# A change to a kernel

A Trainium2 kernel in raw Bass. Each change is traced through the code before it is run; then its result is given, and at the end why.

## The inputs

From the reference program:

~~~python
D_MODEL = 1024
BATCH = 1
SEQ = 256
DEPTH = 2
GRID_W = 64
CTX_LEN = 256
D_MIX = D_MODEL
HEAD_DIM = 64
CONV_CH = D_MIX // 4
CONV_K = 3
ATT_HEADS = D_MIX // 2 // HEAD_DIM
ATT_KV_HEADS = 2
ATT_GROUP = ATT_HEADS // ATT_KV_HEADS
WINDOW = 128
BLOCK = 128
GLA_HEADS = D_MIX // 4 // HEAD_DIM
GLA_DK = HEAD_DIM
GLA_DV = HEAD_DIM
GLA_RANK = 16
GLA_NORMALIZER = 16.0
GLA_CHUNK = 32
D_FF = ((8 * D_MODEL + 3 * 256 - 1) // (3 * 256)) * 256
N_MOD = 6
ROPE_BASE = 10000.0
EPS = 1e-6
COL_SIZES = (CONV_CH, CONV_CH, CONV_CH,
             ATT_HEADS * HEAD_DIM, ATT_KV_HEADS * HEAD_DIM, ATT_KV_HEADS * HEAD_DIM,
             GLA_HEADS * GLA_DK, GLA_HEADS * GLA_DK, GLA_HEADS * GLA_DV, GLA_HEADS * GLA_DV,
             2 * GLA_RANK)
N_IN = sum(COL_SIZES)
COL_SPLITS = tuple(int(v) for v in np.cumsum(COL_SIZES)[:-1])
N_MEM = 256
MLSTM_HEADS = 4
MLSTM_HEAD_DIM = D_MODEL // 16
MLSTM_WIDTH = MLSTM_HEADS * MLSTM_HEAD_DIM
MLSTM_CHUNK = 64
MLSTM_CONV = 4
def setup_inputs(seed=0):
    out = dict(first_inputs(seed))
    for name, value in second_inputs(seed + 1).items():
        if name != "x":
            out[name + "_2"] = value
    return out
def setup_inputs(seed=0):
    import zlib
    import numpy as np
    out = dict(_drawn_inputs(seed))
    spreads = {}
    factors = {'attn_sink': 3.886,
     'gla_norm_g': 3.989,
     'mlstm_b_i_2': 51.435,
     'conf_ln_b_2': 3.094,
     'norm_xattn_w_2': 3.54,
     'norm_final_w_2': 8.481,
     'mlstm_norm_w_2': 3.621}
    for name, (base, spread) in spreads.items():
        noise = np.random.default_rng([zlib.crc32(name.encode()), seed]).standard_normal(out[name].shape)
        drawn = base * np.exp(spread * noise) if base else spread * noise
        out[name] = __import__('jax').numpy.asarray(drawn.astype(out[name].dtype))
    for name, factor in factors.items():
        out[name] = (out[name] * factor).astype(out[name].dtype)
    return out
~~~

## The kernel

This version passes the check below. Parts that the changes do not touch are left out, as marked.

~~~python
from contextlib import ExitStack
import numpy as np
import concourse.bass as bass
from concourse import mybir
F32 = mybir.dt.float32
F32R = mybir.dt.float32r
U8 = mybir.dt.uint8
ALU = mybir.AluOpType
ACT = mybir.ActivationFunctionType
AX = mybir.AxisListType
P = 128
D = 1024
KT = D // P
T = 256
TT = T // P
EPS = 1e-6
DEPTH = 2
FF = 2816
FT = FF // P
# ... lines 20 to 26 left out
MOD_PIECES = 6 * D // 256
# ... lines 28 to 33 left out
    at, n = {}, 0
# ... lines 35 to 43 left out
        at[name, 0] = (n, n + width)
# ... lines 45 to 47 left out
CONST = {}
N_CONST = 0
for _name, _w in (("mean", P), ("pair", 2), ("ident", P), ("head_mean", P), ("tri", P), ("tri_r", P), ("ones", P),
# ... lines 51 to 64 left out
def split_place(s):
    kinds = stream_kinds()
    at = [n for n, kind in enumerate(kinds) if kind == "split"]
    return at[s] if s < len(at) else s - len(at) + len(kinds)
def build(nc, A, y_out):
    with ExitStack() as ctx:
        place = {"at": -(-nc.sbuf_base // 32) * 32}
        def sb(name, shape, dt=F32, over=None):
            n = int(np.prod(shape[1:])) * (1 if dt == U8 else 4)
            at = place[over] if over else place["at"]
            if not over:
                place[name] = at
# ... lines 77 to 87 stand in the diff
        ring = sb("ring", [P, SLOTS, PIECE])
        ring_lo = sb("ring_lo", [P, SLOTS, PIECE], F32R, over="ring")
        ring_hi = sb("ring_hi", [P, SPLITS, PIECE], F32R)
        cst = sb("cst", [P, N_CONST])
        vec = sb("vec", [P, N_VEC])
        lvl_mask = sb("lvl_mask", [P, LEVELS, P], U8)
        gate_w = sb("gate_w", [64, DEPTH, 256])
        modT = sb("modT", [P, DEPTH, 48, 2])
        a1 = sb("a1", [P, DEPTH, 2, KT, 2])
        c_in = sb("c_in", [P, KT * 2])
        c_mat = sb("c_mat", [P, KT, 32])
        rows_a = sb("rows_a", [P, 16, 256], over="a_hi")
        sc = sb("sc", [P, 96])
        overflow = sb("overflow", [P, 1], mybir.dt.int32)
        assert place["at"] <= nc.sbuf_usable_end
        psum = ctx.enter_context(nc.psum_tensor("psum", [P, 8, 512], F32))
        bank = [psum[:, i, :] for i in range(8)]
        Zt = Z[:, :].rearrange("p (f n) -> p f n", n=2 * T)
        hflat = hT[:, :, :].rearrange("p a b -> p (a b)")
        mixflat = mixT[:, :, :].rearrange("p a b -> p (a b)")
        def const(name, lo=0, hi=None):
            a, b = CONST[name]
            return cst[:, a + lo:(b if hi is None else a + hi)]
# ... lines 111 to 114 left out
        def sem(name):
            if name not in sems:
                sems[name] = ctx.enter_context(nc.semaphore(name))
            return sems[name]
        def await_next(e, name, n=1):
            k = seen[e.engine, name] = seen.get((e.engine, name), 0) + n
            e.wait_ge(sem(name), k)
# ... lines 122 to 125 left out
        def link(e, ins):
            name = f"own_{str(e.engine).split('.')[-1]}"
            ins.then_inc(sem(name), 1)
            await_next(e, name)
# ... lines 130 to 136 left out
        stream = {"n": 0, "s": 0, "release": False}
        splits, wanted = {}, {}
        LOOP = 2 * FFN_PIECES
        def piece_slot(pe, it=0):
            n, s = stream["n"], stream["s"]
            stream["n"] += 1
            stream["s"] += 1
            pe.wait_ge(sem("piece_split"), s + 1 + it * LOOP)
            return ring_hi[:, s % SPLITS, :], ring_lo[:, n % SLOTS, :]
# ... lines 146 to 150 left out
        def split_ahead(e, who, more=1, it=0, upto=None):
            wanted[who] = wanted.get(who, AHEAD) + more
            end = wanted[who] if upto is None else min(wanted[who], upto)
            for s in range(splits.get(who, 0), end):
                n = split_place(s)
                raw, hi, lo = ring[:, n % SLOTS, :], ring_hi[:, s % SPLITS, :], ring_lo[:, n % SLOTS, :]
                if who == "act":
# ... lines 158 to 160 left out
                    e.activation(hi, raw, ACT.Copy).then_inc(sem("piece_rounded"), 1)
# ... lines 162 to 165 left out
        def mm(pe, *args, last_of=None, **kw):
            ins = pe.matmul(*args, **kw)
            if last_of:
                ins.then_inc(sem(last_of), 1)
            elif stream["release"]:
                ins.then_inc(sem("piece_used"), 1)
                stream["release"] = False
            return ins
# ... lines 174 to 177 left out
        def pe_products(pe, groups, ready, who=None, late=None, at=range(4), inside=lambda k: None, before=lambda g: None):
# ... lines 179 to 181 left out
            def term(g, k):
# ... lines 183 to 185 left out
                for i, (w, a) in enumerate(((hi, 0), (hi, 1), (lo, 0))):
                    last = k == len(terms) - 1 and i == 2
                    mm(pe, bank[at[g % 4]][:, 0:n], stationary(w, a), moving(w, a), start=k == 0 and i == 0, stop=last,
                       last_of=f"product_in_{whose(g, who)}" if last else None)
# ... lines 190 to 212 left out
        def take_products(e, me, groups, who=None, between=lambda g: None, upto=None, at=range(4)):
            for g, (_, rows_, n, evs, held) in enumerate(groups):
# ... lines 215 to 221 left out
                for ev in evs:
                    if ev[0] == "copy":
                        _, out, scale, a, b = ev
# ... lines 225 to 245 left out
        def h(part, k, a, b):
            return (h_lo if part else a_hi)[:, k, a:b]
        def mix(part, k, a, b):
            return (mix_lo if part else a_hi)[:, k, a:b]
        def copy(out, n, scale=1.0):
            return [("copy", out, scale, 0, n)]
        def feature_major(outs, a, b, scale=1.0, rows_=P):
# ... lines 253 to 258 left out
        def token_major(outs, first=0, lo=0, n=256, held="new"):
# ... lines 260 to 267 left out
        def pe_norm(pe, n0, n1):
            for k in range(KT):
                await_next(pe, "squared")
                mm(pe, bank[0][:, n0:n1], const("mean"), hT[:, k, n0:n1], start=k == 0, stop=k == KT - 1,
                   last_of="mean_square" if k == KT - 1 else None)
        def pe_mean(pe, b, tiles, n0, n1, last_of="mean_square"):
            sq = base(pe, "squared")
            for k in tiles:
# ... lines 276 to 279 left out
                mm(pe, bank[b][:, n0:n1], const("mean"), hT[:, k, n0:n1], start=k == tiles[0], stop=k == tiles[-1],
                   last_of=last_of if k == tiles[-1] else None)
            advance(pe, "squared", KT)
        def act_square(act, k, n0, n1, gains=None):
# ... lines 284 to 312 left out
        def act_rms(act, b, n0, n1):
# ... lines 314 to 316 left out
            act.activation(rs, rs, ACT.Exp, scale=-0.5).then_inc(sem("inverse_rms"), 1)
# ... lines 318 to 353 left out
        def dve_later_half(dve, segment, first):
            def step(g):
                if first <= g < first + KT:
                    dve_norm_tile(dve, [segment], g - first)
                if first < g <= first + KT:
                    dve_rest_tile(dve, [segment], g - first - 1, "late_split")
            return step
        rs_last = hT[:, 0, T:2 * T]
        def pe_last_norm(pe, pre):
            for k in range(KT):
                if k % 2 == 0:
                    pe.wait_ge(sem("last_squared"), 4 * (pre == "o") + k // 2 + 1)
                mm(pe, bank[2][:, 0:T], const("mean"), hT[:, k, 0:T], start=k == 0, stop=k == KT - 1,
                   last_of="last_mean" if k == KT - 1 else None)
        def act_last_norm(act, pre):
            act.preload_act_table_set("natural_log")
            for b in range(4):
                act.wait_ge(sem(pre + "_x_added"), N_EXP * 4 + b + 1)
                act.activation(hT[:, 2 * b:2 * b + 2, 0:T], xT[:, 2 * b:2 * b + 2, 0:T], ACT.Square)\
# ... lines 373 to 375 left out
            act.activation(rs_last, rs_last, ACT.Exp, scale=-0.5).then_inc(sem("last_root"), 1)
        def dve_last_norm(dve, pre):
            dve.wait_ge(sem("last_root"), 1 + (pre == "o"))
            for k in range(KT):
                ins = dve.scalar_tensor_tensor(hT[:, k, 0:T], xT[:, k, 0:T], v("final2", 0, k, k + 1), rs_last,
                                               ALU.mult, ALU.mult)
                if k % 4 == 3:
                    ins.then_inc(sem("y_ready"), 1)
        def act_split_mix(act, tiles, n):
            for k in tiles:
                act.activation(a_hi[:, k, 0:n], mixT[:, k, 0:n], ACT.Copy).then_inc(sem("mix_rounded"), 1)
        def dve_split_mix(dve, tiles, n):
            for k in tiles:
                await_next(dve, "mix_rounded")
# ... lines 390 to 409 stand in the diff
            for k in range(KT):
                await_next(pe, ready)
                for f in range(2):
                    for half in range(2):
# ... lines 414 to 420 stand in the diff
                between(f)
            for q in range(2 * FT):
                half, f = divmod(q, FT)
                if q % 4 == 0:
                    w = piece_slot(pe, )
# ... lines 426 to 435 stand in the diff
            act.preload_act_table_set("silu_and_others")
            for f in range(FT + 1):
                if f < FT:
# ... lines 439 to 450 stand in the diff
                split_ahead(act, "act")
                if j in (FT // 4 + 1, FT // 2 - 1):
                    half = int(j > FT // 4 + 1)
                    for q in range(4 * half, 4 * half + 4):
                        act.wait_ge(sem("down_added"), run * 8 + q + 1)
                        act_square(act, q, off, off + T, gains)
        def dve_ffn(dve, run, off, gains, upto=4, n1=None, between=lambda f: None):
            n1 = off + T if n1 is None else n1
# ... lines 459 to 471 stand in the diff
                if j == FT // 4 + 1:
                    for k in range(1, 4):
                        dve_sum_squares(dve, k, off, n1, k + 1 == upto)
# ... lines 475 to 480 stand in the diff
                    dve.scalar_tensor_tensor(x, ps, gains(q), x, ALU.mult, ALU.add).then_inc(sem("down_added"), 1)
            for k in range(4, upto):
                dve_sum_squares(dve, k, off, n1, k + 1 == upto)
            advance(dve, "squared", KT)
        BUF, TURN, MIX = 3, 2, 3
        def s_buf(pair, i, e):
            b = 2 * (i % BUF) + e
            return hflat[:, b * 514:(b + 1) * 514] if pair["sinks"] else hT[:, b, 0:T]
        def pt_buf(pair, j, e):
            b = 2 * (j % 2) + e
# ... lines 491 to 495 left out
        def pe_attention(pe, pairs, between=lambda i: None):
# ... lines 497 to 499 left out
            for i in range(n + MIX):
                if i < n:
# ... lines 502 to 506 left out
                    for j in range(len(p["scores"][0])):
                        for e in range(2):
                            l, r, m = p["scores"][e][j]
                            last = j == len(p["scores"][0]) - 1
                            mm(pe, bank[(6 if p["apart"] else 0) + e][:, 0:m], l, r, start=j == 0, stop=last,
                               last_of=("decays_in" if p["apart"] else "scores") if last else None)
                    if i >= 1 and p["apart"]:
                        pe.wait_ge(sem("scores_read"), s_rd + 2 * i)
                    for e in range(2 if p["apart"] else 0):
                        l, r = p["apart"][e]
                        mm(pe, bank[e][:, 0:p["nk"]], l, r, start=True, stop=True, last_of="scores")
# ... lines 518 to 546 left out
        def act_attention(act, pairs, between=lambda i: None):
            n = len(pairs)
            nm, td, mx, sk = (base(act, x) for x in ("neg_max", "turned", "mixed", "sink_put"))
            for i in range(n + MIX):
                if i < n:
# ... lines 552 to 555 left out
                    for e in range(2):
                        neg = cols(i, NEG_MAX)[:, e:e + 1]
                        if p["apart"]:
                            s = s_buf(p, i, e)[:, 0:p["nk"]]
                            act.activation(s, s, ACT.Exp, bias=neg).then_inc(sem("exps"), 1)
# ... lines 561 to 670 left out
        lr_ones = Zt[0:64, 17, :]
        def lrT(d):
            return Zt[32 * d:32 * d + 16, 17, :]
        def pe_mod_piece(pe, m):
# ... lines 675 to 677 left out
            for k in range(KT):
                q = slice(k % 4 * 32, k % 4 * 32 + 32)
                mm(pe, bank[6 + m % 2][q, 0:256], c_mat[:, k, :], w[:, k * 256:(k + 1) * 256], start=k < 4, stop=k >= 4,
                   last_of="mod_sums" if k == KT - 1 else None)
            stream["release"] = True
# ... lines 683 to 688 left out
        def act_mod_rows(act, m):
            act.wait_ge(sem("mod_sums"), m + 1)
            act.activation(mod_row(m), bank[6 + m % 2][:, 0:256], ACT.Copy).then_inc(sem("mod_rows"), 1)
        def pe_mod_columns(pe, ms):
            pe.wait_ge(sem("mod_rows"), ms.stop)
            for m in ms:
                for j in range(2):
                    mm(pe, bank[7][:, 256 + 4 * m + 2 * j:258 + 4 * m + 2 * j], mod_row(m)[:, j * P:(j + 1) * P],
                       const("pair"), start=True, stop=True, last_of="mod_columns" if m == ms.stop - 1 and j == 1 else None)
        def dve_mod_take(dve, first, n):
            layer, p = divmod(first, MOD_PIECES)
            link(dve, dve.tensor_tensor(modT[:, layer, 2 * p:2 * (p + n), :],
# ... lines 701 to 707 stand in the diff
                    ins = dve.scalar_tensor_tensor(a1[:, layer, i, :, :], modT[:, layer, lo:lo + 8, :], 1.0,
                                                   v(name, layer).unsqueeze(2).to_broadcast([P, KT, 2]),
                                                   ALU.add, ALU.mult)
                    link(dve, ins)
        IN_HEADS = (range(EARLY, EARLY + 12), range(MOD_PIECES + EARLY, MOD_PIECES + EARLY + 4))
        IN_LEVELS = (range(IN_HEADS[0].stop, MOD_PIECES + EARLY), range(IN_HEADS[1].stop, 2 * MOD_PIECES))
        def pe_first(pe):
# ... lines 715 to 723 left out
        def act_first(act):
            act.wait_ge(sem("c_in"), 16)
            act.wait_ge(sem("c_cleared"), 1)
            act.activation(c_mat[:, :, 0:2], c_in[:, :].rearrange("p (k s) -> p k s", s=2), ACT.Silu)\
# ... lines 728 to 777 left out
        def act_in_steps(act, layer):
            def step(g):
                if g in (GATES_IN + 1, GATES_IN + 2):
                    act_log_sigmoid(act, Z[:, 1024 * (g - GATES_IN - 1):1024 * (g - GATES_IN)])
                if g == TURNS + 1:
                    await_next(act, "values_turned")
                    act.activation(tok[:, :].rearrange("p (t n) -> p t n", t=4)[:, :, 0:P],
                                   bank[7].rearrange("p (t n) -> p t n", t=4), ACT.Copy).then_inc(sem("values_taken"), 1)
# ... lines 786 to 822 left out
        HALVES = (slice(0, HD), slice(HD, P))
        def b1_pairs(layer):
            pairs = []
            for s in range(2 if layer == 0 else 1):
                for t in range(4):
                    for q in range(TT):
# ... lines 829 to 836 left out
                        pairs.append(dict(apart=None, nk=nk, mask=mask, init=sinks, sinks=sinks,
# ... lines 838 to 840 left out
                            place=[(r, slice(0, P)) for r in HALVES], out=mixT[:, 2 + t, at]))
# ... lines 842 to 851 left out
        gO = psum[:, 0:2, :].rearrange("p b (u c n) -> p c (b u) n", u=2, c=2)
# ... lines 853 to 857 left out
        def pe_gla_gates(pe, layer):
            for t in range(4):
                for d in range(2):
                    ps = bank[4 + 2 * d + t // 2][:, (t % 2) * 256:(t % 2 + 1) * 256]
                    at = slice(32 * d, 32 * d + 17)
                    mm(pe, ps, lr_ones[at, t * P:(t + 1) * P], gate_w[at, layer, :], start=True, stop=True,
                       last_of="gates" if t % 2 else None)
# ... lines 865 to 891 left out
        def dve_gla_logs(dve):
            for g, t_abs in gate_halves:
                link(dve, dve.tensor_scalar(g, g, 0.0, 1.0 / 16, ALU.min, ALU.mult))
            for g, t_abs in gate_halves:
                await_next(dve, "log1p")
                dve.scalar_tensor_tensor(g, t_abs, -1.0 / 16, g, ALU.mult, ALU.add).then_inc(sem("log_gates"), 1)
# ... lines 898 to 942 left out
        def act_gla_levels(act, layer):
            n = 2 * T if layer == 0 else T
            for l in range(LEVELS):
                for d in range(2):
                    await_next(act, "level_decay")
                    e = gE[d][:, :, 0:n]
                    act.activation(e, e, ACT.Exp).then_inc(sem("level_exp"), 1)
# ... lines 950 to 955 left out
                if l in (3, 4):
                    d = l - 3
                    act.activation(gQ[:, d, :, 0:n], gB[d][:, :, 0:n], ACT.Exp).then_inc(sem("query_exp"), 1)
# ... lines 959 to 966 left out
        def dve_gla_levels(dve, layer):
# ... lines 968 to 1018 left out
            first, end = batch(layer)
            await_next(dve, "mod_columns", len(IN_LEVELS[layer]) // 2 + 1)
            if layer == 0:
                dve_mod_take(dve, first, MOD_PIECES - first)
                first = MOD_PIECES
# ... lines 1024 to 1028 left out
        def pe_gla_out(pe, layer):
# ... lines 1030 to 1044 left out
            def step(b):
                await_next(pe, "keys_copied")
                for j in (2 * b, 2 * b + 1):
                    t = STEPS[j][1]
                    for c in range(2):
                        mm(pe, kv(j)[:, c * P:(c + 1) * P], gKt[:, j, c * P:(c + 1) * P],
                           tok[:, t * 384 + P + c * P:t * 384 + P + (c + 1) * P], start=True, stop=True,
                           last_of="state_step" if j % 2 and c == 1 else None)
# ... lines 1053 to 1061 left out
            first = base(pe, "state_first")
            own = base(pe, "state")
            uses = [(i, d) for i in range(3) for d in range(2) if ORDER[d][i + 1] in outs]
            for i, d in uses:
                t = ORDER[d][i + 1]
                if i == 0:
                    pe.wait_ge(sem("state_first"), first + d + 1)
                else:
                    pe.wait_ge(sem("state"), own + 2 * (i - 1) + d + 1)
                for c in range(2):
                    for r in range(2):
                        rr = slice(r * HD, (r + 1) * HD)
                        last = (i, d) == uses[-1] and c == 1 and r == 1
# ... lines 1075 to 1078 left out
        def act_gla_out(act, layer):
            split_ahead(act, "act", 0)
            for b in range(3):
                await_next(act, "keys_turned")
                act.activation(gKt[:, 2 * b:2 * b + 2, :].rearrange("p j n -> p (j n)"), bank[4 + b][:, :], ACT.Copy)\
                   .then_inc(sem("keys_copied"), 1)
            for d in range(2):
                await_next(act, "state_step")
                act.activation(gS[:, state(d, 0), :, :].rearrange("p c n -> p (c n)"), kv(2 * d), ACT.Copy)\
                   .then_inc(sem("state_first"), 1)
            advance(act, "state_step", 1)
        def dve_gla_out(dve, layer):
            n = 2 * T if layer == 0 else T
            def step(d, i):
                t = ORDER[d][i]
                j = STEPS.index((d, t))
                for c in range(2):
                    ins = dve.scalar_tensor_tensor(gS[:, state(d, i), c, :], gS[:, state(d, i - 1), c, :],
                                                   gD[:, d, t, c:c + 1], kv(j)[:, c * P:(c + 1) * P], ALU.mult, ALU.add)
                link(dve, ins)
                dve.nop().then_inc(sem("state"), 1)
# ... lines 1100 to 1105 left out
            split_ahead(dve, "dve", 1)
            await_next(dve, "state_step")
            for d in range(2):
                step(d, 2)
            dve_split_mix(dve, range(2, 6), n)
        gSq = hflat[:, 0:1024].rearrange("p (c n) -> p c n", c=2)
        gR = hflat[:, 1024:2048].rearrange("p (c n) -> p c n", c=2)
# ... lines 1113 to 1121 stand in the diff
            n = 2 * T if layer == 0 else T
# ... lines 1123 to 1147 stand in the diff
            res = []
            for d in range(KT):
                c = d % per_piece
                w_ = per_piece * P
                terms = [((lambda w, _, k=k, c=c: w[:, k * w_ + c * P:k * w_ + (c + 1) * P]),
                          (lambda _, p, k=k: mix(p, k, 0, n))) for k in tiles]
                evs = [("resid", xT[:, d, s * T:(s + 1) * T], gains(d, s), s * T, (s + 1) * T) for s in range(n // T)]
                res.append((terms, P, n, evs, "new" if c == 0 else "same"))
            return res
        UP = mixT[:, 0:5, :].rearrange("p a b -> p (a b)")[:, 0:4 * 259].rearrange("p (c n) -> p c n", c=4)
# ... lines 1158 to 1161 left out
        BH = Z[:, 18 * 512:18 * 512 + 1536].rearrange("p (h n) -> p h n", h=4)
# ... lines 1163 to 1174 left out
        def z2(i):
            return Zt[:, i, 0:T]
        def b2_groups(layer):
            g = feature_major([z2(8), z2(9)], 0, T)
            g += feature_major([z2(6), z2(7)], 0, T)
# ... lines 1180 to 1201 left out
        def pe_mixer(pe, layer):
            def step(g):
                if g == CONV:
                    w = whole_slot(pe)
                    pe.wait_ge(sem("shifted"), 256 * (layer + 1))
                    for c in range(2):
                        for m in range(8):
                            for q in range(4):
                                at = ((c * 4 + q) * 8 + m) * 32
                                mm(pe, bank[5][32 * q:32 * q + 32, c * T:(c + 1) * T], w[:, at:at + 32],
                                   CPS[:, c, q, 4 * m:4 * m + T], start=m == 0, stop=m == 7,
                                   last_of="conv_sums" if m == 7 and q == 3 else None)
# ... lines 1214 to 1219 left out
                if g == MEANS:
                    await_next(pe, "conv_out", 2)
                    for c in range(2):
                        mm(pe, bank[6][:, 0:T], const("mean"), z2(6 + c), start=c == 0, stop=c == 1,
                           last_of="ln_mean" if c == 1 else None)
                if g == VARS:
                    for c in range(2):
                        await_next(pe, "ln_squared")
                        mm(pe, bank[7][:, 0:T], const("mean"), z2(8 + c), start=c == 0, stop=c == 1,
                           last_of="ln_var" if c == 1 else None)
            return step
        def act_mixer(act, layer):
            def step(g):
# ... lines 1233 to 1241 left out
                if g == MEANS + 1:
                    for c in range(2):
                        await_next(act, "ln_centred")
                        act.activation(z2(8 + c), z2(6 + c), ACT.Square).then_inc(sem("ln_squared"), 1)
                if g == VARS:
                    await_next(act, "ln_var")
                    link(act, act.activation(rms2(0), bank[7][:, 0:T], ACT.Ln, bias=EPS, scale=4.0))
                    act.activation(rms2(0), rms2(0), ACT.Exp, scale=-0.5).then_inc(sem("ln_rms"), 1)
# ... lines 1250 to 1318 left out
        def dve_decay_columns(dve, j):
# ... lines 1320 to 1322 left out
            both = cst[:, CONST["ones"][0]:CONST["strict"][1]]
# ... lines 1324 to 1332 left out
        def fox_pairs():
            pairs = []
            for c in range(4):
                for q in range(TT):
                    nk, at = (q + 1) * P, slice(q * P, (q + 1) * P)
                    pairs.append(dict(apart=None, nk=nk, mask=causal(q), init=[3 * NEG] * 2, sinks=None,
# ... lines 1339 to 1341 left out
                        place=[(r, slice(0, P)) for r in HALVES], out=mixT[:, 4 + c, at]))
            return pairs
        def mlstm_pairs():
            pairs = []
            for c in range(2):
                for q in range(TT):
                    nk, at = (q + 1) * P, slice(q * P, (q + 1) * P)
                    pairs.append(dict(nk=nk, mask=causal(q), init=[FC[:, q, 2 * c + e:2 * c + e + 1] for e in range(2)],
# ... lines 1350 to 1352 left out
                        place=[(r, slice(0, P)) for r in HALVES], out=Zt[:, 6 + c, at]))
# ... lines 1354 to 1366 left out
        def dve_mix_step(dve, layer):
            def step(i):
                if i in (2, 3):
                    dve_split_mix(dve, (i,), T)
                c = (i - 7) // 2
                if i % 2 == 1 and 0 <= c < 4:
                    dve_split_mix(dve, (4 + c,), T)
# ... lines 1374 to 1401 stand in the diff
            for j in range(2):
                g += feature_major([z2(2 * j), z2(2 * j + 1)], 0, T, float(P) ** -0.5)
            for j in range(2):
                g += feature_major([z2(4 + 2 * j), z2(5 + 2 * j)], T, 2 * T)
            for j in range(2):
                g += token_major([tok[:, t * 768 + 256 * j:t * 768 + 256 * (j + 1)] for t in range(2)], 2)
            return g
        def x_pairs():
            return [dict(apart=None, nk=T, mask=const("masks", 128, 384), init=[3 * NEG] * 2, sinks=None,
                         scores=[[(Zt[:, h, q * P:(q + 1) * P], z2(4 + h), T)] for q in range(TT)],
                         v=[[tok[:, t * 768 + h * P:t * 768 + (h + 1) * P] for t in range(2)]] * 2,
                         place=[(slice(0, P), slice(q * P, (q + 1) * P)) for q in range(TT)],
                         out=mixT[:, h, 0:T]) for h in range(4)]
# ... lines 1415 to 1418 left out
        CMP = mixT[:, 0, 0:128].rearrange("p (t i j) -> p t i j", t=2, i=N_EXP)
        EQ = mixT[:, 1, 0:16].rearrange("p (t e) -> p t e", t=2)
# ... lines 1421 to 1423 left out
        y_e = Z[:, 7680:8704]
        silu_b = [Z[:, 8704 + i * 256:8960 + i * 256] for i in range(2)]
        hid_tok = [Z[:, 9216 + i * 256:9472 + i * 256] for i in range(2)]
        place_w = [Z[:, 9728 + i * 256:9984 + i * 256] for i in range(2)]
        select_w = Z[:, 10240:10496].rearrange("p (t n) -> p t n", t=2)
        select = Zr[:, 10496:11008].rearrange("p (t u n) -> p t u n", t=2, u=2)
        g_part = [a_hi[:, 4 * i:4 * i + 4, :].rearrange("p a b -> p (a b)") for i in range(2)]
        g_sums = [psum[:, 6:8, :].rearrange("p a b -> p (a b)"), psum[:, 0:2, :].rearrange("p a b -> p (a b)")]
        def hid_e(f, part):
            return Zr[:, (2 * f + part) * P:(2 * f + part + 1) * P]
# ... lines 1434 to 1475 left out
        def act_router(act):
            await_next(act, "logits_below_max")
            act.activation(EX[:, :, :], EX[:, :, :], ACT.Exp).then_inc(sem("logits_exp"), 1)
# ... lines 1479 to 1484 left out
        def pe_router(pe):
# ... lines 1486 to 1493 left out
            for b, last in ((1, "tri"), (2, "ones")):
                mm(pe, bank[b][:, 0:N_EXP], const("ones"), RK[:, 0, :], start=True, stop=False)
                mm(pe, bank[b][:, 0:N_EXP], const(last), RK[:, 1, :], start=False, stop=True,
                   last_of="choice_counts" if b == 2 else None)
# ... lines 1498 to 1514 left out
        def pe_gather(pe, pre, r, pair):
            pe.wait_ge(sem(pre + "_selected"), r + 1)
            for k in range(KT if pair else 0):
# ... lines 1518 to 1520 left out
                for t in range(2):
                    mm(pe, g_sums[k // 4][:, k % 4 * T:(k % 4 + 1) * T], g_tok[2 + t][:, k * P:(k + 1) * P],
                       select[:, t, :, :].rearrange("p u n -> p (u n)"), start=False, stop=t == 1,
                       last_of=pre + "_gathered" if k % 4 == 3 and t == 1 else None)
# ... lines 1525 to 1527 left out
        def act_gather(act, pre, r, i, pair):
# ... lines 1529 to 1534 left out
            act.activation(place_w[i], bank[3][:, 0:T], ACT.Copy).then_inc(sem(pre + "_gates_placed"), 1)
# ... lines 1536 to 1598 left out
        def act_expert(act, pre, r, i, it, pair):
# ... lines 1600 to 1615 left out
            for j in range(PAIRS):
                if j:
                    split_ahead(act, "act", it=it)
                if j == PAIRS // 2 + 1:
                    act.wait_ge(sem(pre + "_down"), r * 2 + 1)
                    act.activation(y_e[:, 0:512], bank[4], ACT.Copy).then_inc(sem(pre + "_y_copied"), 1)
                    act_gather(act, pre, r + 1, 1 - i, pair + 1 if i == 1 else None)
            act.wait_ge(sem(pre + "_down"), r * 2 + 2)
            act.activation(y_e[:, 512:1024], bank[5], ACT.Copy).then_inc(sem(pre + "_y_copied"), 1)
# ... lines 1625 to 1666 left out
        def act_experts(act, pre, first):
            n0, w0 = splits["act"], wanted["act"]
            for _ in range(2):
                act.nop().then_inc(sem(pre + "_y_copied"), 1)
# ... lines 1671 to 1703 left out
        def act_two_norms(act):
# ... lines 1705 to 1707 left out
            act.activation(rs_two, rs_two, ACT.Exp, scale=-0.5).then_inc(sem("inverse_rms"), 1)
# ... lines 1709 to 1723 left out
        def act_mem_root(act, f):
            if f == MEM_SQUARES:
                act.wait_ge(sem("mem_in"), 16)
            if MEM_SQUARES <= f < MEM_SQUARES + KT:
                k = f - MEM_SQUARES
                act.activation(hT[:, k, T:2 * T], xT[:, k, T:2 * T], ACT.Square).then_inc(sem("mem_squared"), 1)
            if f == MEM_ROOT:
                act.wait_ge(sem("mem_mean"), 1)
                link(act, act.activation(rs_mem, bank[4][:, 0:T], ACT.Ln, bias=EPS))
                act.activation(rs_mem, rs_mem, ACT.Exp, scale=-0.5).then_inc(sem("mem_root"), 1)
                act.preload_act_table_set("silu_and_others")
        def dve_mem_norm(dve, f):
# ... lines 1736 to 1747 left out
            for k in (2 * k, 2 * k + 1) if 0 <= k < KT // 2 else ():
                dve.tensor_tensor(xT[:, k, T:2 * T], xT[:, k, T:2 * T], rs_mem, ALU.mult).then_inc(sem("mem_normed"), 1)
# ... lines 1750 to 1765 left out
        def _(sp):
# ... lines 1767 to 1771 left out
            for n in range(2 * SLOTS):
                if n == 2:
                    sp.dma_start(xT[:, :, 0:T], A["xT"]).then_inc(sem("x_in"), 16)
                    sp.dma_start(xT[:, :, T:2 * T], A["ctxT"]).then_inc(sem("x_in"), 16)
# ... lines 1776 to 1780 left out
                if n == EARLY:
                    sp.dma_start(cst[:, N_FIRST:N_CONST], A["constants"][:, N_FIRST:N_CONST]).then_inc(sem("rest_in"), 16)
                    sp.dma_start(Z[:, 0:LEVELS * P], A["level_masks"]).then_inc(sem("rest_in"), 16)
# ... lines 1784 to 1801 left out
            for half in range(2):
                sp.wait_ge(sem("y_ready"), half + 1)
                tiles = slice(4 * half, 4 * half + 4)
                sp.dma_start(y_out[:, tiles, :], hT[:, tiles, 0:T]).then_inc(sem("y_stored"), 16)
# ... lines 1806 to 1860 left out
        def _(act):
# ... lines 1862 to 1890 left out
            for layer in range(DEPTH):
# ... lines 1892 to 1918 left out
                else:
# ... lines 1920 to 1928 left out
                    act.nop()
        @block.vector
        def _(dve):
            for layer in range(DEPTH):
                n = 2 * T if layer == 0 else T
                if layer == 0:
                    dve_first(dve)
                await_next(dve, "inverse_rms")
                if layer == 0:
                    dve_apply(dve, [b1_segment(0, 0, 0), b1_segment(0, 0, 1)])
                else:
                    dve_apply(dve, [b1_segment(1, 0, 0)])
# ... lines 1941 to 1947 stand in the diff
                phase_end(dve)
                dve_attention(dve, b1_pairs(layer))
                phase_end(dve)
                dve_gla_levels(dve, layer)
                dve_gla_out(dve, layer)
                dve_gla_norm(dve, layer)
                total = dve_sum_residual(n)
                take_products(dve, "dve", out_groups(range(KT), n, gate_gain(layer, 0), 2), "dve", lambda g: total(dve, g),
# ... lines 1956 to 2007 left out
        def _(pool):
            for layer in range(DEPTH):
                pool_sinks(pool, b1_pairs(layer), layer * B1_PHASES // DEPTH + 1)
            pool.dma_start(xT[:, :, T:2 * T], A["memT"]).then_inc(sem("mem_in"), 16)
# ... lines 2012 to 2039 left out
    after = np.where(r[None, :] >= r[:, None], 0.0, NEG)
# ... lines 2041 to 2148 left out
        stream=np.concatenate(pieces, 0), xT=turned(i["x"][0]), ctxT=turned(i["ctx"][0]), memT=turned(i["mem_2"][0]),
# ... lines 2150 to 2159 left out
~~~

## The check

Each version is built for the chip and then run in the instruction-level simulator with its race detector on. The run must end, and the outputs must be finite and agree with the reference within bounds. A version can fail by a data race, a semaphore race, a deadlock, NaN or inf, wrong values, a read of memory that it has not written, or a refusal by the build. The simulator fills memory that was never written with NaN and refuses most reads of bytes that still belong to an earlier tile. The race detector takes semaphore waits and drains, with what follows from them, as order. Queue order serves between TensorE's matmuls and transposes, except in the row-tile case below; on another engine it does not order a compute instruction's write after an earlier compute instruction's read, whatever the distance. It also counts as data races, when nothing orders them, two engines on one PSUM bank and 32-partition quadrant, reads included; two matmuls from different row tiles of one tiling mode into one bank and quadrant; and two Pool instructions in which different Q7 cores both read or both write the same 16 partitions, the cores being counted from each operand's start partition. A wait on an engine's compute instruction covers its earlier compute instructions. Most reads of SBUF or PSUM bytes last written under another tensor's name are refused, padding included.

## Change 1, to the kernel above

~~~diff
--- before.py
+++ after.py
@@ -77,11 +77,12 @@
                 place["at"] += -(-n // 32) * 32
             return nc.alloc_sbuf_tensor_at(name, shape, dt, offset=at)
         xT = sb("xT", [P, KT, 2 * T])
-        hT = sb("hT", [P, KT, 2 * T])
-        h_lo = sb("h_lo", [P, KT, 2 * T], F32R, over="hT")
+        h_parts = sb("h_parts", [P, 2, KT, 2 * T], F32R)
+        a_hi, h_lo = h_parts[:, 0], h_parts[:, 1]
+        place["a_hi"], place["h_lo"] = place["h_parts"], place["h_parts"] + KT * 2 * T * 4
+        hT = sb("hT", [P, KT, 2 * T], over="h_lo")
         mixT = sb("mixT", [P, KT, 2 * T])
         mix_lo = sb("mix_lo", [P, KT, 2 * T], F32R, over="mixT")
-        a_hi = sb("a_hi", [P, KT, 2 * T], F32R)
         Z = sb("Z", [P, FT * 2 * T])
         Zr = sb("Zr", [P, FT * 2 * T], F32R, over="Z")
         tok = sb("tok", [P, 4 * 384])
@@ -390,20 +391,30 @@
                 dve.tensor_tensor(mix_lo[:, k, 0:n], mixT[:, k, 0:n], a_hi[:, k, 0:n].bitcast(F32),
                                   ALU.subtract).then_inc(sem("mix_split"), 1)
         THREE = ((0, 0), (0, 1), (1, 0))
+        def hid_parts(f):
+            return Zr[:, f * 2 * T:(f + 1) * 2 * T]
         def hid(f, part, of=None):
             at = f * 2 * T + part * T
             return (Zr if of is None else of)[:, at:at + T]
         def ups(run):
             return bank[4:8] if run == 1 else bank[0:4]
+        def up_parts(run, f):
+            first = (4 if run == 1 else 0) + 2 * (f % 2)
+            x = psum[:, first:first + 2, :].rearrange("p b (u n) -> p b u n", u=2)
+            return x[:, :, 0, :], x[:, :, 1, :]
+        def up_sums(f):
+            return mixT[:, 2 + f % 2, :].rearrange("p (b n) -> p b n", b=2)
+        def up_rests(f):
+            return mixT[:, 4 + f % 2, :].rearrange("p (b n) -> p b n", b=2)
+        APART = FT - 2
         def downs(run, half):
             return bank[0:4] if (run == 1) != (half == 1) else bank[4:8]
         def pe_ffn(pe, run, off=0, ready="h_split", between=lambda f: None):
             def up(w, f, half, k):
-                for i, (wp, ap) in enumerate(THREE):
-                    last = k == KT - 1 and i == 2
-                    mm(pe, ups(run)[2 * (f % 2) + half][:, 0:T], w[wp][:, k * 256 + half * P:k * 256 + (half + 1) * P],
-                       h(ap, k, off, off + T), start=k == 0 and i == 0, stop=last,
-                       last_of="up" if last and half else None)
+                out, at, last = ups(run)[2 * (f % 2) + half], slice(k * 256 + half * P, k * 256 + (half + 1) * P), k == KT - 1
+                mm(pe, out, w[0][:, at], h_parts[:, :, k, off:off + T], start=k == 0, stop=False)
+                mm(pe, out[:, 0:T], w[1][:, at], h(0, k, off, off + T), start=False, stop=last,
+                   last_of="up" if last and half else None)
                 if k == KT - 1 and half:
                     stream["release"] = True
             w = [piece_slot(pe), piece_slot(pe)]
@@ -414,7 +425,7 @@
                         up(w[f], f, half, k)
             for f in range(2, FT):
                 w = piece_slot(pe)
-                pe.wait_ge(sem("hidden_full"), run * FT + f - 1)
+                pe.wait_ge(sem("up_summed"), run * FT + f - 1)
                 for half in range(2):
                     for k in range(KT):
                         up(w, f, half, k)
@@ -426,10 +437,16 @@
                 if half == 0:
                     pe.wait_ge(sem("hidden"), run * FT + f + 1)
                 for d in range(4):
+                    out, at = downs(run, half)[d], slice((q % 4) * 512 + d * P, (q % 4) * 512 + (d + 1) * P)
+                    if f < APART:
+                        mm(pe, out, w[0][:, at], hid_parts(f), start=f == 0, stop=False,
+                           last_of="down_rest" if f == APART - 1 else None)
+                        mm(pe, out[:, 0:T], w[1][:, at], hid(f, 0), start=False, stop=False)
+                        continue
                     for i, (wp, ap) in enumerate(THREE):
                         last = f == FT - 1 and i == 2
-                        mm(pe, downs(run, half)[d][:, 0:T], w[wp][:, (q % 4) * 512 + d * P:(q % 4) * 512 + (d + 1) * P],
-                           hid(f, ap), start=f == 0 and i == 0, stop=last, last_of="down" if last else None)
+                        mm(pe, out[:, 0:T], w[wp][:, at], hid(f, ap), start=False, stop=last,
+                           last_of="down" if last else None)
                 if q % 4 == 3:
                     stream["release"] = True
         def act_ffn(act, run, off, gains=None, between=lambda f: None):
@@ -439,12 +456,14 @@
                     split_ahead(act, "act")
                     act.wait_ge(sem("up"), run * FT + f + 1)
                     if f >= 2:
-                        act.wait_ge(sem("hidden_full"), run * FT + f - 1)
-                    act.activation(mixT[:, f % 2, 0:T], ups(run)[2 * (f % 2)][:, 0:T], ACT.Silu)\
-                       .then_inc(sem("silu"), 1)
+                        act.wait_ge(sem("up_summed"), run * FT + f - 1)
+                    act.activation(up_rests(f), up_parts(run, f)[1], ACT.Copy).then_inc(sem("up_rest"), 1)
                 if f >= 1:
                     act.wait_ge(sem("hidden_full"), run * FT + f)
                     act.activation(hid(f - 1, 0), hid(f - 1, 1, Z), ACT.Copy).then_inc(sem("hidden_rounded"), 1)
+                if f < FT:
+                    act.wait_ge(sem("up_summed"), run * FT + f + 1)
+                    act.activation(mixT[:, f % 2, 0:T], up_sums(f)[:, 0, :], ACT.Silu).then_inc(sem("silu"), 1)
                 between(f)
             act.preload_act_table_set("natural_log")
             for j in range(FT // 2):
@@ -459,13 +478,16 @@
             for f in range(FT + 1):
                 if f < FT:
                     split_ahead(dve, "dve")
-                    dve.wait_ge(sem("silu"), run * FT + f + 1)
-                    dve.tensor_tensor(hid(f, 1, Z), mixT[:, f % 2, 0:T], ups(run)[2 * (f % 2) + 1][:, 0:T], ALU.mult)\
-                       .then_inc(sem("hidden_full"), 1)
+                    dve.wait_ge(sem("up_rest"), run * FT + f + 1)
+                    dve.tensor_tensor(up_sums(f), up_parts(run, f)[0], up_rests(f), ALU.add)                       .then_inc(sem("up_summed"), 1)
                 if f >= 1:
                     dve.wait_ge(sem("hidden_rounded"), run * FT + f)
                     dve.tensor_tensor(hid(f - 1, 1), hid(f - 1, 1, Z), hid(f - 1, 0).bitcast(F32), ALU.subtract)\
                        .then_inc(sem("hidden"), 1)
+                if f < FT:
+                    dve.wait_ge(sem("silu"), run * FT + f + 1)
+                    dve.tensor_tensor(hid(f, 1, Z), mixT[:, f % 2, 0:T], up_sums(f)[:, 1, :], ALU.mult)\
+                       .then_inc(sem("hidden_full"), 1)
                 between(f)
             for j in range(FT // 2):
                 split_ahead(dve, "dve")
@@ -475,6 +497,11 @@
                 if j not in (FT // 4, FT // 2 - 1):
                     continue
                 half = int(j > FT // 4)
+                for q in range(4 * half, 4 * half + 4):
+                    dve.wait_ge(sem("down_rest"), run * 8 + q + 1)
+                    rest, x = downs(run, half)[q % 4][:, T:2 * T], xT[:, q, off:off + T]
+                    ins = dve.scalar_tensor_tensor(x, rest, gains(q), x, ALU.mult, ALU.add)
+                link(dve, ins)
                 for q in range(4 * half, 4 * half + 4):
                     dve.wait_ge(sem("down"), run * 8 + q + 1)
                     ps, x = downs(run, half)[q % 4][:, 0:T], xT[:, q, off:off + T]
@@ -701,7 +728,6 @@
                                         bank[7][:, 256 + 4 * first:256 + 4 * (first + n)].rearrange("p (j s) -> p j s", s=2),
                                         v("b_mod", layer, 2 * p, 2 * (p + n)).unsqueeze(2).to_broadcast([P, 2 * n, 2]),
                                         ALU.add))
-            dve.nop().then_inc(sem("mod_taken"), 1)
             for i, name in ((0, "norm1"), (1, "norm2")):
                 lo = 8 + 24 * i
                 if 2 * p <= lo < 2 * (p + n):
@@ -1113,9 +1139,9 @@
         def pe_head_means(pe, layer):
             n = 2 * T if layer == 0 else T
             for c in range(2):
-                await_next(pe, "gla_squared")
+                await_next(pe, "head_squared")
                 mm(pe, bank[5 + c][:, 0:n], const("head_mean"), gSq[:, c, 0:n], start=True, stop=True,
-                   last_of="gla_mean_square")
+                   last_of="head_mean_square")
         def by_tile(x, n):
             return x[:, 0:n].rearrange("p (t n) -> p t n", n=P)
         def act_gla_norm(act, layer):
@@ -1123,25 +1149,25 @@
             act.preload_act_table_set("natural_log")
             await_next(act, "gla_sum")
             for c in range(2):
-                act.activation(by_tile(gSq[:, c, :], n), gO[:, c, 0:n // P, :], ACT.Square).then_inc(sem("gla_squared"), 1)
+                act.activation(by_tile(gSq[:, c, :], n), gO[:, c, 0:n // P, :], ACT.Square).then_inc(sem("head_squared"), 1)
             for c in range(2):
-                await_next(act, "gla_mean_square")
+                await_next(act, "head_mean_square")
                 ins = act.activation(gR[:, c, 0:n], bank[5 + c][:, 0:n], ACT.Ln, bias=EPS)
             link(act, ins)
             for c in range(2):
-                act.activation(gR[:, c, 0:n], gR[:, c, 0:n], ACT.Exp, scale=-0.5).then_inc(sem("gla_rms"), 1)
+                act.activation(gR[:, c, 0:n], gR[:, c, 0:n], ACT.Exp, scale=-0.5).then_inc(sem("head_rms"), 1)
             for c in range(2):
-                await_next(act, "gla_normed")
+                await_next(act, "head_normed")
                 act_split_mix(act, (6 + c,), n)
         def dve_gla_norm(dve, layer):
             n = 2 * T if layer == 0 else T
             for c in range(2):
-                await_next(dve, "gla_rms")
+                await_next(dve, "head_rms")
                 link(dve, dve.scalar_tensor_tensor(by_tile(gR[:, c, :], n), by_tile(gR[:, c, :], n), v("gla_g", layer),
                                                    gO[:, c, 0:n // P, :], ALU.mult, ALU.mult))
                 dve.tensor_tensor(mixT[:, 6 + c, 0:n], gR[:, c, 0:n], Zt[:, 15 + c, 0:n], ALU.mult)\
-                   .then_inc(sem("gla_normed"), 1)
-            await_next(dve, "gla_normed", 2)
+                   .then_inc(sem("head_normed"), 1)
+            await_next(dve, "head_normed", 2)
             dve_split_mix(dve, (6, 7), n)
         OUT_BANKS = (2, 3, 4, 7)
         def out_groups(tiles, n, gains, per_piece):
@@ -1374,28 +1400,28 @@
             return step
         def act_m_square(act, layer, c):
             act.wait_ge(sem("heads_out"), heads_before[layer] + 10 + 2 * c)
-            act.activation(z2(8 + c), z2(6 + c), ACT.Square).then_inc(sem("m_squared"), 1)
+            act.activation(z2(8 + c), z2(6 + c), ACT.Square).then_inc(sem("head_squared"), 1)
         def pe_m_means(pe):
             for c in range(2):
-                await_next(pe, "m_squared")
-                mm(pe, bank[2 + c][:, 0:T], const("head_mean"), z2(8 + c), start=True, stop=True, last_of="m_mean_square")
+                await_next(pe, "head_squared")
+                mm(pe, bank[2 + c][:, 0:T], const("head_mean"), z2(8 + c), start=True, stop=True, last_of="head_mean_square")
         def act_m_norm(act, layer):
             act_m_square(act, layer, 1)
             act.preload_act_table_set("natural_log")
-            await_next(act, "m_mean_square", 2)
+            await_next(act, "head_mean_square", 2)
             both = Zt[:, 12:14, T:2 * T]
             link(act, act.activation(both, psum[:, 2:4, 0:T], ACT.Ln, bias=EPS))
-            act.activation(both, both, ACT.Exp, scale=-0.5).then_inc(sem("m_rms"), 1)
+            act.activation(both, both, ACT.Exp, scale=-0.5).then_inc(sem("head_rms"), 1)
             for c in range(2):
-                await_next(act, "m_normed")
+                await_next(act, "head_normed")
                 act_split_mix(act, (c,), T)
         def dve_m_norm(dve, layer):
-            await_next(dve, "m_rms")
+            await_next(dve, "head_rms")
             for c in range(2):
                 link(dve, dve.scalar_tensor_tensor(z2(6 + c), z2(6 + c), v("m_norm", layer, c, c + 1), rms2(c),
                                                    ALU.mult, ALU.mult))
-                dve.tensor_tensor(mixT[:, c, 0:T], z2(6 + c), z2(4 + c), ALU.mult).then_inc(sem("m_normed"), 1)
-            await_next(dve, "m_normed", 2)
+                dve.tensor_tensor(mixT[:, c, 0:T], z2(6 + c), z2(4 + c), ALU.mult).then_inc(sem("head_normed"), 1)
+            await_next(dve, "head_normed", 2)
             dve_split_mix(dve, (0, 1), T)
         def x_groups(layer):
             g = []
@@ -1941,7 +1967,7 @@
                 if layer == 0:
                     dve.wait_ge(sem("rest_in"), 48)
                     link(dve, dve.tensor_copy(lvl_mask[:, :, :].rearrange("p l n -> p (l n)"), Z[:, 0:LEVELS * P]))
-                dve.memset(lr_ones, 1.0).then_inc(sem("masks_taken"), 1)
+                dve.memset(lr_ones, 1.0)
                 later = dve_later_half(dve, b1_segment(1, 0, 1), 0) if layer else lambda g: None
                 steps = dve_in_steps(dve, layer)
                 take_products(dve, "dve", b1_groups(layer), B1_WHO, lambda g: (later(g), steps(g)), FIRST_SPLITS[layer])
~~~

### Trace

1. The hunks in order.
- Allocation: `h_parts` [P, 2, 8, 512] F32R holds `a_hi` and `h_lo` as slices; `hT` lies over the second half.
- Helpers: `hid_parts`, `up_parts`, `up_sums` (mixT tiles 2, 3), `up_rests` (mixT tiles 4, 5), `APART` = 20.
- `up`: two matmuls in place of three, the first 512 columns wide.
- `pe_ffn`: the bank-reuse wait moves from `hidden_full` to `up_summed`.
- Down matmuls: 512 wide for f < 20, new semaphore `down_rest`.
- `act_ffn`: Copy from PSUM into `up_rests` (`up_rest`); Silu now reads `up_sums`.
- `dve_ffn`: add into `up_sums` (`up_summed`); the multiply moves later.
- `dve_ffn` down part: four new reads of `downs(run, half)[q % 4][:, T:2 * T]`.
- The `mod_taken` and `masks_taken` increments are removed.
- `gla_*` and `m_*` semaphores merge into `head_*`.

2. Space and names. `h_parts` is 2·8·512·4 = 32768 bytes, equal to the old `hT` plus `a_hi`; the total is unchanged. `place["a_hi"]` is set, so `rows_a` still resolves. The moving operand `h_parts[:, :, k, off:off + T]` is read under the name `h_parts`, and writes to `a_hi` and `h_lo` now carry that name, both being slices of it. The norm code that writes them is left out. The step between parts is 4096 elements, below the 16-bit limit of 32768, and stays inside the row.

3. Up matmuls. `out` is a whole bank, 512 fp32 columns, the legal maximum. At k = 0 `start=True` clears the bank's bits and writes all 512 columns; columns 0:256 gather hi·hi + lo·hi, columns 256:512 gather hi·lo. Banks of f and f+1 differ: run 0 uses 0, 1 for even f and 2, 3 for odd f. `up_parts(run, f)` gives [0] = columns 0:256 and [1] = columns 256:512 of those two banks, matching `ups`. The three products are all present.

4. Up chain, run 0. f = 0: PE raises `up` to 1; ACT waits `up` ≥ 1, copies, `up_rest` = 1; DVE waits `up_rest` ≥ 1, adds, `up_summed` = 1; ACT waits `up_summed` ≥ 1, Silu, `silu` = 1; DVE multiplies, `hidden_full` = 1. Do ACT and DVE read banks 0, 1 together? `dve.wait_ge(sem("up_rest"), run * FT + f + 1)` puts the DVE read after the copy. f = 2: PE waits `up_summed` ≥ 1, after both readers of banks 0, 1. f = 21: PE waits ≥ 20, the add of f = 19. The add has one PSUM input, which is legal.

5. SBUF reuse in the up chain. `up_rests(f)` is rewritten after `up_summed` ≥ f − 1, the add of f − 2 that read it. `up_sums(f)` is rewritten by the add of f; its earlier readers are Silu(f − 2) on ACT and multiply(f − 2) on DVE. The add waits `up_rest` ≥ f + 1; that copy follows, on ACT, Silu(f − 2) and the round-copy of f − 2, which in trip f − 1 waited `hidden_full` ≥ f − 1, the multiply of f − 2. At f = 2: `hidden_full` ≥ 1, multiply(0). Both readers are covered. Silu(f) overwrites mixT tile f % 2 after the same wait. No wait is circular: ACT trip f needs `hidden_full` ≥ f from DVE trip f − 1 and `up_summed` ≥ f + 1 from the head of DVE trip f, which needs only ACT's first copy. Whether the `between` steps use mixT tiles 2 to 5 lies in lines left out.

6. Down sums. For f < 20, `hid_parts(f)` is hi then lo, 512 columns, read after `hidden` ≥ f + 1. Columns 256:512 finish at f = 19. For f = 20, 21 the three products go into columns 0:256 with `start=False`. `down_rest` rises four times per half, eight per run, matching `run * 8 + q + 1`. With `piece_used`: the release is set at q % 4 == 3; q = 19 and q = 41 carry `down_rest`. q = 19 has q % 4 = 3, so the release lands on q = 20; q = 41 follows q = 40, which took the release. Even a `last_of` matmul only defers it by one instruction. The arithmetic is right: x + g·rest + g·ps.

7. The new DVE read against TensorE. Run 0, half 0: `downs(0, 0)` = banks 4 to 7. At f = 19, d = 0, `mm(pe, out, w[0][:, at], hid_parts(f), ..., last_of="down_rest" ...)` raises `down_rest` to 1. The next PE instruction is `mm(pe, out[:, 0:T], w[1][:, at], hid(f, 0), start=False, stop=False)`, again into bank 4, all 128 partitions. Then f = 20 and f = 21 write three matmuls each into `out[:, 0:T]` of bank 4; `down` for d = 0 rises only at f = 21, i = 2. DVE at j = FT // 4 = 5 does `dve.wait_ge(sem("down_rest"), run * 8 + q + 1)` and reads bank 4 columns 256:512. Seven later PE writes to bank 4 remain.

8. Is the read ordered after those writes? DVE's earlier waits are tested. In trips j = 0 to 5 it calls `split_ahead(dve, "dve")`, which splits pieces ahead of PE; its waits are left out. A slot wait on `piece_used` covers PE only up to the first matmul of a later piece. Pieces hold four q each: piece 5 spans q = 20 to 23, so the writes at f = 20, 21 belong to piece j = 5, whose release lands at q = 24. The old code placed the `down` wait at j = 5, and the purpose of `down_rest` is to run before it. For half 1, j = 10 is the last trip and piece 10 spans q = 40 to 43, f = 18 to 21; its release falls on the first matmul of the next phase. So likely no earlier DVE wait covers f = 20, 21 of half 1.

9. Are the writes ordered after the read? Between f = 19 and f = 21 PE waits only on `piece_slot` (`piece_split`, at q = 20) and, in half 0, `hidden`. The reads raise only `own_*` through `link`. In half 1, q = 41, 42, 43 have no wait at all between them: q % 4 ≠ 0 and `half == 0` is false. The read of banks 0 to 3 and PE's writes are therefore unordered both ways. The Trainium skill, page "PSUM — Partial Sum Buffer", states that two engines on one bank and quadrant collide even on disjoint columns, and that guards go by bank, not address. The check counts this as a data race.

10. Merged semaphores. `await_next` counts per engine and name. Per GLA use: `head_squared` +2, PE awaits 2; `head_mean_square` +2, ACT awaits 2; `head_rms` +2, DVE awaits 2; `head_normed` +2, ACT 2, DVE 2. Per mLSTM use: +2/2, +2/2, +1/1, +2/2. Each name keeps one incrementing engine, so the counts agree.

11. Removed increments. The diff removes no wait on `mod_taken` or `masks_taken`, and no printed line waits on either; a surviving wait would sit in lines left out. The removed nop increment ordered no data, a nop not being a completion signal. `lr_ones` is read by PE in `pe_gla_gates`, whose call is left out.

12. Weighing. Space, operand shapes, sums and the up chain close on printed lines. The read of `downs(run, half)[q % 4][:, T:2 * T]` after `down_rest` shares bank and quadrants with PE matmuls that nothing orders against it, a missing order present on every schedule and met in the first FFN run. The unseen waits of step 11 are only a possibility. The forecast is a data race, a PSUM bank conflict.

Verdict before the run: it fails with a data race (chance of passing: 7 in 100).

### Result

The version failed with a data race.

~~~text
PsumBankConflict: PSUM bank conflict (core 0): DVE READ(psum) and the earlier PE WRITE(psum) both use PSUM bank 4, partitions 0-31, and nothing orders them: the earlier instruction is PE instruction #2405 and engine DVE is only synchronized with PE instructions through #2391.
Prior Instruction I-3040 :  PE Matmult out=[dt.float32@psum_set+2048:[[4096, 128], [1, 256]]] in=[dt.float32r@Zr_55_set+10752:[[11264, 128], [1, 256]], dt.float32r@ring_lo_58_set+4608:[[12288, 128], [1, 128]]] start_tensor_calc=False stop_tensor_calc=True tile_size=(128, 128) tile_position=(0, 0)  update:S[down]++1
Current Instruction I-22966 : DVE TensorScalarPtr wait:S[down_rest]>=1 out=[dt.float32@xT_49_set:[[4096, 128], [1, 256]]] in=[dt.float32@psum_set+2304:[[4096, 128], [1, 256]], dt.float32@modT_64_set+80:[[192, 128], [1, 1]], dt.float32@xT_49_set:[[4096, 128], [1, 256]]] op0=AluOpType.mult reverse0=False op1=AluOpType.add reverse1=False apply_transpose=False is_tensor_scalar_addr=False is_scalar_tensor_tensor=True is_tensor_tensor_scan=False negate_second_output=False 
~~~

## Trying a fix

Steps 7 to 9 found it. PE #2405 is the closing `down` matmul of q = 0 in bank 4 at f = 21; #2391, 14 earlier, is the first at f = 20. The DVE read at psum+2304 waits only `down_rest` >= 1. It has to wait for `down`.

~~~diff
--- before.py
+++ after.py
@@ -440,6 +440,5 @@
                     out, at = downs(run, half)[d], slice((q % 4) * 512 + d * P, (q % 4) * 512 + (d + 1) * P)
                     if f < APART:
-                        mm(pe, out, w[0][:, at], hid_parts(f), start=f == 0, stop=False,
-                           last_of="down_rest" if f == APART - 1 else None)
+                        mm(pe, out, w[0][:, at], hid_parts(f), start=f == 0, stop=False)
                         mm(pe, out[:, 0:T], w[1][:, at], hid(f, 0), start=False, stop=False)
                         continue
@@ -499,5 +498,5 @@
                 half = int(j > FT // 4)
                 for q in range(4 * half, 4 * half + 4):
-                    dve.wait_ge(sem("down_rest"), run * 8 + q + 1)
+                    dve.wait_ge(sem("down"), run * 8 + q + 1)
                     rest, x = downs(run, half)[q % 4][:, T:2 * T], xT[:, q, off:off + T]
                     ins = dve.scalar_tensor_tensor(x, rest, gains(q), x, ALU.mult, ALU.add)
~~~

`down` rises on the last matmul into each bank, so both halves and every run read finished banks, and `down_added` still follows all the reads. `down` keeps its eight per run. Neither q = 19 nor q = 41 has a pending release, so dropping `down_rest` moves no `piece_used`. What remains is risk hidden behind the first race: left-out `between` steps touching mixT tiles 2 to 5, or names over `h_parts`. A pass is likely. Chance of passing: 77 in 100.

The patched version passed the check.

The pass confirms that waiting on `down` in the first loop closes the bank conflict; it was not run on a chip. The patch cures the fault. Waiting for `down` was not the only possible order: the later matmuls could instead have been made to wait for the read. The patch gives up the overlap of the rest reads with the f = 20 and 21 matmuls. The branch `if f < APART:` still issues the wide matmuls, but keeping three narrow products for f = 20 and 21 no longer serves that overlap. The second loop's `down` wait is now redundant. Dropping the `down_rest` increment was not tested alone. The `between` risk was a guess at left-out lines.

## Why change 1 failed

The rule is in the Trainium skill, page "PSUM — Partial Sum Buffer": two engines on one bank and 32-partition quadrant collide even on disjoint columns. Before the change, VectorE read these banks only after `down`, raised by the last matmul into each bank.

A chip would be harmed whenever the accesses overlap: that page reports `PSUM_COLLISION`, status 1004, and mostly wrong data for colliding readers (not run here).

The trace in hindsight. Steps 7 and 9 decided it, and both hold: PE writes to the bank remain after `down_rest`, and nothing orders them against the read. One sentence of step 11 is false: the removed `dve.nop().then_inc(sem("mod_taken"), 1)` followed `link(dve, ...)`, which waits on DVE for the completion of the `modT` write, so that increment did signal completion. The error did not touch the verdict.

Step 8 rested on the left-out waits of `split_ahead` and made its case by argument only for half 1. The message settles half 0 of the first run: no earlier DVE wait covers the f = 21 write. Steps 2, 5 and 11 also rested on left-out lines: the norm writers, the `between` steps, and any surviving waits on `mod_taken` or `masks_taken`. The patched version changes only the down part and passes, so those doubts close for the simulator's check. The runs showed no second fault.

To carry over. When a change adds an early semaphore so that VectorE or ScalarE can read finished columns of a PSUM bank, list every later matmul into the same bank and quadrant. Each of them must be ordered either before the read or after it; disjoint columns give no protection.
